# A change to a kernel

A Trainium2 kernel in raw Bass. Each change is traced through the code before it is run; then its result is given, and at the end why.

## The inputs

From the reference program:

~~~python
D_MODEL = 1024
BATCH = 1
SEQ = 512
DEPTH = 1
D_MIX = D_MODEL
D_REC = D_MIX // 2
D_ATT = D_MIX - D_REC
N_LRU_BLOCKS = 8
LRU_BLOCK = D_REC // N_LRU_BLOCKS
LRU_C = 8.0
CONV_WIDTH = 4
HEAD_DIM = 64
N_HEADS = D_ATT // HEAD_DIM
DILATED_PATTERNS = ((128, 1), (512, 4), (2048, 16))
ROPE_THETA = 10000.0
NORM_EPS = 1e-6
NEG_INF = -1e30
D_IN_PROJ = 2 * D_REC + 4 * D_ATT
SPLIT_IDX = (D_REC, 2 * D_REC, 2 * D_REC + D_ATT, 2 * D_REC + 2 * D_ATT, 2 * D_REC + 3 * D_ATT)
GRID_W = 64
CTX_LEN = 256
N_BRANCH = 3
BRANCH_WIDTH = D_MODEL // 2
POOL_WINDOWS = (2, 4, 8, 16)
POOL_GROUPS = len(POOL_WINDOWS)
POOL_GROUP_DIM = BRANCH_WIDTH // POOL_GROUPS
DIFF_HEAD_DIM = 64
DIFF_HEADS = BRANCH_WIDTH // (2 * DIFF_HEAD_DIM)
DIFF_V_DIM = 2 * DIFF_HEAD_DIM
DIFF_QK_WIDTH = DIFF_HEADS * 2 * DIFF_HEAD_DIM
DIFF_V_WIDTH = DIFF_HEADS * DIFF_V_DIM
ROPE_AXIS_FREQS = DIFF_HEAD_DIM // 4
Q_BLOCK = 128
RWKV_HEAD = 64
RWKV_HEADS = BRANCH_WIDTH // RWKV_HEAD
DECAY_LORA = 64
def setup_inputs(seed=0):
    out = dict(first_inputs(seed))
    for name, value in second_inputs(seed + 1).items():
        if name != "x":
            out[name + "_2"] = value
    return out
def setup_inputs(seed=0):
    import zlib
    import numpy as np
    out = dict(_drawn_inputs(seed))
    spreads = {}
    factors = {'conv_b': 3.531,
     'b_rg_a': 8.0,
     'b_rg_x': 8.0,
     'norm1_g_2': 4.24,
     'norm2_g_2': 3.234,
     'pool_scale_2': 3.405,
     'q_norm_g_2': 8.0,
     'k_norm_g_2': 8.0,
     'lambda_qk_2': 4.548,
     'subln_g_2': 27.596,
     'decay_w2_2': 6.55,
     'aaa_a0_2': 2.711,
     'aaa_a2_2': 3.628,
     'k_k_2': 22.417,
     'k_a_2': 3.399,
     'gn_w_2': 43.028,
     'gn_b_2': 64.0}
    for name, (base, spread) in spreads.items():
        noise = np.random.default_rng([zlib.crc32(name.encode()), seed]).standard_normal(out[name].shape)
        drawn = base * np.exp(spread * noise) if base else spread * noise
        out[name] = jnp.asarray(drawn.astype(out[name].dtype))
    for name, factor in factors.items():
        out[name] = (out[name] * factor).astype(out[name].dtype)
    return out
~~~

## The kernel

This version passes the check below. Parts that the changes do not touch are left out, as marked.

~~~python
import math
from contextlib import ExitStack
import numpy as np
import concourse.bass as bass
from concourse import mybir
F = mybir.dt.float32
I32 = mybir.dt.int32
U32 = mybir.dt.uint32
ALU = mybir.AluOpType
ACT = mybir.ActivationFunctionType
AX = mybir.AxisListType.X
D = 1024
S = 512
CTX = 256
NP = 16
NO = 8
NB = NP + NO
ROUND = 12582912.0
KAPPA = math.exp(-0.5)
EPS = 1e-6
# ... lines 21 to 27 stand in the diff
    ("k_a", 4), ("r_k", 4), ("pscale", 4), ("b_mod", 16), ("npre", 8),
]
COLS = {}
_o = 0
# ... lines 32 to 35 left out
CONST_SPEC = [
    ("ident", 128), ("ones", 128), ("blk64", 128), ("perm1", 128), ("perm2", 128), ("tri", 128),
    ("selp", 36), ("invf", 1), ("sgn", 1), ("iota32", 32), ("grp32", 32), ("iota128", 128), ("ind", 32), ("pick", 3),
]
MASK_SPEC = [("lm0", 6 * 64), ("lm1", 6 * 64), ("si0", 128), ("si1", 128), ("rs0", 512), ("rs1", 512), ("id64", 64), ("rest", 448)]
ROPE_SPEC = [("cos2", 512), ("sin2", 512), ("cnt", 2048)]
# ... lines 42 to 47 left out
CONSTS, NCONST = offsets(CONST_SPEC)
# ... lines 49 to 60 left out
    def up(self, *name):
        self.n += 16
        self.at[name] = self.n
        return self.sem, 16
    def __getitem__(self, name):
        return self.sem, self.at.get(name if isinstance(name, tuple) else (name,), 0)
class Line:
# ... lines 68 to 72 left out
    def wait_ge(self, *tokens):
        for sem, value in tokens:
            if value > self.seen.get(id(sem), 0):
                self.seen[id(sem)] = value
                self.e.wait_ge(sem, value)
    def then_inc(self, *name):
        if not self.chain:
            self.ins.then_inc(self.sem, 1)
            self.n += 1
        assert self.dry or self.at[name] == self.n, name
        assert not self.dry or name not in self.at, name
        self.at[name] = self.n
        return self
    def mark(self, *name):
        self.at[name] = self.n
    def last(self):
        return self.sem, self.n
# ... lines 90 to 101 left out
    def dma(self, out, in_, signal):
        self.e.dma_start(out, in_).then_inc(*signal)
    def gather(self, out, src, idx, signal):
        self.e.indirect_dma_start(out, None, src, bass.IndirectOffsetOnAxis(ap=idx, axis=0)).then_inc(*signal)
    def scatter(self, dst, idx, src, signal):
        self.e.indirect_dma_start(dst, bass.IndirectOffsetOnAxis(ap=idx, axis=0), src, None).then_inc(*signal)
    def tt(self, out, a, b, op):
        self.begins()
        return self.ends(self.e.tensor_tensor(out, a, b, op))
    def ts(self, out, a, s1, s2, op0, op1=None):
        self.begins()
        if s2 is None:
            return self.ends(self.e.tensor_scalar(out, a, s1, None, op0))
        return self.ends(self.e.tensor_scalar(out, a, s1, s2, op0, op1))
    def stt(self, out, a, s, b, op0, op1):
        self.begins()
        return self.ends(self.e.scalar_tensor_tensor(out=out, in0=a, scalar=s, in1=b, op0=op0, op1=op1))
    def cp(self, out, a):
        self.begins()
        return self.ends(self.e.tensor_copy(out, a))
# ... lines 122 to 127 left out
    def red(self, out, a, op, negate=None):
        self.begins()
        return self.ends(self.e.tensor_reduce(out, a, AX, op, negate=negate))
    def pred(self, out, mask, a):
        self.begins()
        return self.ends(self.e.copy_predicated(out, mask, a))
# ... lines 134 to 136 left out
    def scan(self, out, d0, d1):
        self.begins()
        return self.ends(self.e.tensor_tensor_scan(out, d0, d1, 0.0, ALU.mult, ALU.add))
# ... lines 140 to 148 left out
    def mm(self, out, lhs, rhs, start, stop):
        return self.ends(self.e.matmul(out, lhs, rhs, start=start, stop=stop))
# ... lines 151 to 154 left out
        self.tile, self.place, self.freed = tile, {}, {}
# ... lines 156 to 158 left out
    def take(self, ring, *name):
        i = self.turn.get(ring, 0)
        self.turn[ring] = i + 1
        banks = ring[i % len(ring)]
        banks = banks if isinstance(banks, tuple) else (banks,)
        tokens = [t for b in banks if self.who[b] is not None for t in self.freed.get(self.who[b], ())]
        for b in banks:
            self.who[b] = name
        if len(banks) == 1:
            self.place[name] = self.tile[:, banks[0], :]
        else:
            self.place[name] = self.tile[:, banks[0]:banks[-1] + 1, :].rearrange("p a b -> p (a b)")
        return tokens
    def __getitem__(self, name):
        return self.place[name if isinstance(name, tuple) else (name,)]
    def free(self, token, *name):
        self.freed[name] = (token,)
# ... lines 176 to 190 left out
    def get(self, w, dt=None, **dims):
        a = self.t[:, self.top:self.top + w]
        self.top += w
        assert self.top <= self.n, (self.top, self.n)
        if dt is not None:
            a = a.bitcast(dt)
        if dims:
            names = " ".join(dims)
            a = a.rearrange(f"p ({names}) -> p {names}", **dims)
        return a
def bc(ap, n):
    return ap.unsqueeze(2).broadcast_to([128, ap.shape[1], n])
def bm(ap, n):
    return ap.unsqueeze(1).broadcast_to([128, n, ap.shape[1]])
ALL8 = (0, 1, 2, 3, 4, 5, 6, 7)
# ... lines 206 to 215 left out
class Stream:
    def __init__(self, bufs, counts, order):
        self.bufs, self.counts = bufs, counts
        self.slot = {c: n % len(bufs) for n, c in enumerate(order)}
        self.before = {c: order[n - len(bufs)] for n, c in enumerate(order) if n >= len(bufs)}
# ... lines 221 to 224 left out
    def landed(self, c):
        return self.count(c)["w", c]
MAIN_CHUNKS = [0, 1, 2, 3, 6, 7, 8, 9, 10, 11, 4, 5, *range(14, 24), 12, 13, 24, 25, *range(26, 34), *range(40, 45)]
# ... lines 228 to 238 left out
def build(nc, T_):
# ... lines 240 to 242 left out
    mods2 = internal("mods2", (2, 6144))
# ... lines 244 to 253 left out
    fdv = fd.rearrange("(t p) d -> p t d", p=128)
    ctx = ExitStack()
    with ctx:
# ... lines 257 to 260 left out
        T, V, A, G, Y = Line(sem("s_pe"), False), Line(sem("s_dve"), True), Line(sem("s_act"), True), \
            Line(sem("s_pool"), True), Line(sem("s_sp"), False)
        ps = Psum(PSUM)
        counts = []
        def dma(name):
            counts.append(Count(sem("d_" + name)))
            return counts[-1]
# ... lines 268 to 272 left out
        d_xb, d_re0, d_re1, d_rt, d_fd, d_rc = [
            dma(n) for n in ("xb", "re0", "re1", "rt", "fd", "rc")]
        d_xg, d_yo = [dma("xg0"), dma("xg1")], [dma("yo0"), dma("yo1")]
# ... lines 276 to 280 left out
        ar = Arena(A_, NCOL)
        wbufs = [ar.get(4096) for _ in range(3)]
        W = Stream(wbufs, [dma(f"w{i}") for i in range(3)], MAIN_CHUNKS)
        cst, par, eps = ar.get(NCONST), ar.get(NPARAM), ar.get(4)
        cs, lamc, iov, iovn = ar.get(256, k=8, v=32), ar.get(1), ar.get(16, I32), ar.get(1, I32)
        C = {n: cst[:, a:b] for n, (a, b) in CONSTS.items()}
        P = {n: par[:, a:b] for n, (a, b) in COLS.items()}
        ident, ones = C["ident"], C["ones"]
        mark0 = ar.top
        X, HT = ar.get(4096, t=4, d=1024), ar.get(4096, k=8, s=512)
# ... lines 291 to 317 left out
        ar.top = base + 2048
# ... lines 319 to 335 left out
        ar.top = mark2
# ... lines 337 to 347 left out
        ar.top = mark4
        GW, GBi, B2 = W2.rearrange("p (m s) -> p m s", m=4), A2.rearrange("p (m s) -> p m s", m=4), R
        def place(first, w, **dims):
            for r in (*first, ar):
                if r.top + w <= r.n:
                    return r.get(w, **dims)
            raise AssertionError("no room")
# ... lines 355 to 357 left out
        class Rec:
# ... lines 359 to 383 left out
            def part(self, t, n, c):
                return (R[:, :, 128 * (c - 2):128 * (c - 1)], K[:, :, c4(c)], KK[:, :, c4(c)])[t] if n == 0 else self.own[t]
        c4 = lambda n: slice(128 * n, 128 * n + 128)
        recs = [Rec(d) for d in range(2)]
        GO, GP3 = ar.get(512), [ar.get(512, k=4, n=128) for _ in range(3)]
        b01_top = mark2 + 10240 + SMALL + 8192
        assert b01_top >= mark4
        ar.top = b01_top
        B01, MG = ar.get(4096, b=2, m=4, s=512), ar.get(4096, m=8, s=512)
        gt = [HT[:, i, :] for i in range(8)]
        early = W.buf(42)[:, 0:2048].rearrange("p (m s) -> p m s", m=4)
        br = [early, B01[:, 1], B2]
        ar.top = mark2 + 10240
# ... lines 397 to 405 stand in the diff
        OVi, OVx, cnt, ov, o1, onesr = [ar.get(32) for _ in range(6)]
        EID, EB = ar.get(16), ar.get(32)
        SUM = ar.get(160, t=5, e=32)
        DI, TOK, IDX = ar.get(8, I32, t=4, e=2), ar.get(4, I32), ar.get(NB, I32)
        keep = ar.top
        assert keep == mark2 + 10240 + SMALL, keep - mark2 - 10240
        rowA, gs2, sh2, n2 = [ar.get(1024) for _ in range(4)]
        sq3 = n2
        WRT = ar.get(288, k=8, e=36)
        assert ar.top <= mk_top
        ar.top = mark2 + 2048
        ht3 = [ar.get(1024) for _ in range(4)]
        tt_ = [ar.get(512) for _ in range(2)]
        ar.top = mark2 + 8192
        YO = [ar.get(1024) for _ in range(2)]
        ar.top = keep
# ... lines 422 to 424 left out
        rest += [ar.get(4096), HT.rearrange("p k s -> p (k s)")]
        ar.top = mark2
# ... lines 427 to 430 left out
        rowC = ar.get(1024)
# ... lines 432 to 436 left out
        WE = Stream(ebufs, [dma(f"we{i}") for i in range(8)], used(NP))
# ... lines 438 to 441 left out
        wk = lambda c: W.buf(c).rearrange("p (k n) -> p k n", k=8)
        wq = lambda c: W.buf(c).rearrange("p (k n) -> p k n", k=4)
        q4 = lambda b: b.rearrange("p (q s) -> p q s", q=4)
        def load(c):
            if c in W.before:
                Y.wait_ge(T["w", W.before[c]])
# ... lines 448 to 452 left out
        def modulation_row(j):
            T.wait_ge(V["cs"], W.landed(j), *ps.take(ALL8, "mr", j))
# ... lines 455 to 457 left out
        def modulation_columns(j):
            T.wait_ge(A["mr", j], d_cst["cst"], *ps.take(ALL8, "mc", j))
# ... lines 460 to 463 left out
        def turn8(name, n, h, ring):
            for half in range(2):
                T.wait_ge(*ps.take(ring, name, n, half))
                b = ps[name, n, half]
                for q in range(4):
                    T.tr(b[:, c4(q)], h[:, c4(4 * half + q)], ident)
                T.then_inc(name, n, half)
        def turn8_act(name, n, dst, i):
            A.wait_ge(T[name, n, 0])
            A.act(dst[:, 0:4, c4(i)], q4(ps[name, n, 0]), ACT.Copy).then_inc(name, n, 0)
            ps.free(A.last(), name, n, 0)
        def turn8_dve(name, n, dst, i):
            V.wait_ge(T[name, n, 1])
            V.cp(dst[:, 4:8, c4(i)], q4(ps[name, n, 1])).then_inc(name, n, 1)
            ps.free(V.last(), name, n, 1)
# ... lines 479 to 525 left out
        def pre_vector():
# ... lines 527 to 541 left out
            for i in range(4):
                V.ts(ht1[i], X[:, i, :], small1[:, 24 + i:25 + i], None, ALU.mult).then_inc("n1", i)
# ... lines 544 to 547 left out
            for j in (2, 3):
                columns(j)
                o = mods[:, 4 * j:4 * j + 4]
                V.stt(o, o, 1.0, P["npre"][:, 4 * j - 8:4 * j - 4], ALU.add, ALU.mult).then_inc("gmod", j)
# ... lines 552 to 561 left out
        def proj1_tensor():
            def rotate(c, m):
                yield
                T.wait_ge(V["raw1", c, m], *ps.take(ALL8, "rot1", c, m))
                T.mm(ps["rot1", c, m], C["perm1"], tm[m % 2], True, True).then_inc("rot1", c, m)
            late = Late()
            T.wait_ge(A["ht"], V["ht"])
            for c, m in PROJ1:
                T.wait_ge(W.landed(c), *ps.take(ALL8, "p1", c, m))
# ... lines 571 to 600 left out
        def proj1_vector():
            def rotate(c, m):
# ... lines 603 to 605 left out
                V.cp(raw, b).then_inc("raw1", c, m)
# ... lines 607 to 646 left out
        def ada_tensor(j, q, ring):
            c, M = ada_chunk(j), ada_m(j)
            if q < 2:
                if q == 0:
                    T.wait_ge(W.landed(c), *ps.take(ring, "ada", j))
# ... lines 652 to 687 left out
        def lru_tensor(x):
            m = (x - 2) // 7
            if x % 7 == 2 and m < 4:
                for j in range(2):
                    T.wait_ge(V["xc", m], d_wbd["wbd"], *ps.take(ABANK, "gate", m, j))
                    T.mm(ps["gate", m, j], wbd[:, c4(4 * j + m)], XC[:, m, :], True, True).then_inc("gate", m, j)
            if x in (30, 31):
                if x == 30:
                    T.wait_ge(*ps.take(ABANK, "rs"))
                for m in (2 * x - 60, 2 * x - 59):
                    T.wait_ge(A["rsq", m])
                    T.mm(ps["rs"], ones, tm[m % 2], m == 0, m == 3).then_inc("rs", m)
# ... lines 700 to 742 left out
        def lru_vector(x):
# ... lines 744 to 758 left out
            if x % 7 == 5 and 0 <= m < 4:
                V.stt(tm[3], tm[3], 2.0, tm[4], ALU.mult, ALU.mult).then_inc("ms", m)
# ... lines 761 to 775 left out
        def att_tensor():
            def scores(x):
# ... lines 778 to 780 left out
                T.mm(ps["s1", x][:, 0:n], QT[hb:hb + 64, m, c4(i)], KT[hb:hb + 64, m, 0:n], True, True).then_inc("s1", x)
# ... lines 782 to 784 left out
            for x in range(len(IT1) + 3):
# ... lines 786 to 798 left out
                if 0 <= x - 3 < len(IT1):
                    i, h = IT1[x - 3]
                    if h == 0:
                        T.wait_ge(*ps.take(OBANK, "o1", i))
# ... lines 803 to 843 left out
        def att_vector():
            def gated(i):
                V.wait_ge(T["yt", i])
                V.cp(YBT[:, :, c4(i)], q4(ps["yt", i])).then_inc("ybt", i)
                ps.free(V.last(), "yt", i)
            V.wait_ge(d_lnc["lnc"], d_na["na"])
            for x in range(len(IT1) + 3):
                if x < len(IT1):
# ... lines 852 to 858 left out
                    V.red(st1[:, 56 + x % 3:57 + x % 3], s[:, 0:n], ALU.max, negate=True).then_inc("m1", x)
# ... lines 860 to 862 left out
                if 0 <= x - 3 < len(IT1) and IT1[x - 3][1] == 7:
# ... lines 864 to 876 left out
                    V.stt(y, y, st1[:, 48 + i:49 + i], nbb, ALU.mult, ALU.mult).then_inc("yb", i)
# ... lines 878 to 899 left out
        def out1_tensor():
            T.wait_ge(V["yan"])
            for i in range(4):
                for hf in range(2):
                    T.wait_ge(W.landed(12 + hf), V["ybt", i], *ps.take(ALL8, "mix", i, hf))
# ... lines 905 to 946 left out
        def out1_vector():
# ... lines 948 to 957 left out
            for i in range(4):
# ... lines 959 to 962 left out
                V.cp(mx[:, 512:1024], ps["mix", i, 1]).then_inc("mix", i)
# ... lines 964 to 967 left out
                V.tt(X[:, i, :], X[:, i, :], mx, ALU.add).then_inc("x1", i)
# ... lines 969 to 998 left out
        def proj2_tensor():
            def pooled(m):
                yield
                T.wait_ge(V["pool", m], d_tb["sub"], *ps.take(ALL8, "pw", m))
                T.mm(ps["pw", m], PW[:, m, :], pt[(m + 1) % 2][:, 0:512], True, True).then_inc("pw", m)
            def normed(n, m):
                yield
                w = wide(n)
                T.wait_ge(A["sq", n, m], *ps.take(ALL8, "bs", n, m))
                T.mm(ps["bs", n, m][:, 0:w], C["blk64"], sq_of[n](m), True, True).then_inc("bs", n, m)
                if n != "kc":
                    yield
                    T.wait_ge(V["nrm", n, m], *ps.take(ALL8, "rot2", n, m))
                    T.mm(ps["rot2", n, m], C["perm2"], raw_of[n](m), True, True).then_inc("rot2", n, m)
            late = Late()
            T.wait_ge(*ht_ready())
            for n, m in TILES2:
                c = CHUNK2[n]
                T.wait_ge(W.landed(c), *ps.take(ALL8, "p2", n, m))
# ... lines 1018 to 1029 left out
        def proj2_scalar():
            def normed(n, m):
# ... lines 1032 to 1040 left out
                A.act(sq_of[n](m), ps["bs", n, m][:, 0:w], ACT.Sqrt, bias=eps[:, 0:1], scale=1.0 / 64).then_inc("rt", n, m)
# ... lines 1042 to 1123 left out
            def out(i):
                T.wait_ge(V["yd", i], *ps.take(XBANK, "tb", i))
                for q in range(4):
                    T.tr(ps["tb", i][:, c4(q)], ATN[i % 2][:, c4(q)], ident)
                T.then_inc("tb", i)
# ... lines 1129 to 1187 left out
            def out(i):
                V.wait_ge(T["tb", i])
                V.cp(B1[:, :, c4(i)], q4(ps["tb", i])).then_inc("b1", i)
                ps.free(V.last(), "tb", i)
# ... lines 1192 to 1241 left out
        def proj3_tensor():
            def values(fi):
                for hf in range(2):
                    T.wait_ge(V["sh", fi], *ps.take(ALL8, "vt", fi, hf))
# ... lines 1246 to 1250 left out
            def keys(m):
                for hf, (o, n) in enumerate(((0, 512), (512, 256))):
                    T.wait_ge(A["kq", m], *ps.take(ALL8, "kb", m, hf))
                    T.mm(ps["kb", m, hf][:, 0:n], C["blk64"], kt[m % 2][:, o:o + n], True, True).then_inc("kb", m, hf)
# ... lines 1255 to 1257 left out
            for c, m, fi in TILES3:
                T.wait_ge(W.landed(c))
                w = wk(c)
                if has_c(fi):
                    T.wait_ge(*ps.take(ALL8, "p3c", fi))
# ... lines 1263 to 1265 left out
                T.wait_ge(*ps.take(ALL8, "p3", fi))
# ... lines 1267 to 1369 left out
        def rec_order():
            def slot(n):
# ... lines 1372 to 1437 left out
        def finish_tensor(c, ring, wait):
# ... lines 1439 to 1442 left out
            T.mm(ps["fg", c], SG[:, c4(i)], G2, True, True).then_inc("fg", c)
# ... lines 1444 to 1450 left out
        def finish_scalar(c, st, wait):
# ... lines 1452 to 1457 left out
            A.act(B2[:, :, c4(c - 2)], q4(ps["ft", c]), ACT.Copy).then_inc("b2", c)
            ps.free(A.last(), "ft", c)
            yield
        def finish_vector(d, n, c, q_, st, y_done):
# ... lines 1462 to 1471 left out
            V.red(st[:, 8:16], q3, ALU.add).then_inc("fv", c)
# ... lines 1473 to 1688 left out
        def rec_vector(step, d, n, h_, fin):
# ... lines 1690 to 1692 left out
            flat = lambda a: a.rearrange("p m s -> p (m s)")
            if step == "p2":
# ... lines 1695 to 1698 left out
                V.scan(L[:, back], MM["rs%d" % d][:, back], sig[:, back]).then_inc("ls", d, n)
# ... lines 1700 to 1774 left out
            elif step == "m":
# ... lines 1776 to 1779 left out
                if i < 12:
                    V.tt(B.MP[i % 4], m4(ps["x0", d, n, h_][:, 256:512]), B.MP[(i - 1) % 4], ALU.add)
                    ps.free(V.last(), "x0", d, n, h_)
                    V.tt(B.MP[i % 4], B.MP[i % 4], bc(B.DD[n % 3][:, :, B.halves[h_]], 64), ALU.mult).then_inc("mp", d, i)
# ... lines 1784 to 1796 left out
        def merge_sync():
# ... lines 1798 to 1804 left out
            for j in range(8, 24):
                Y.wait_ge(V["mg", *GJ[j - 8]])
# ... lines 1807 to 1814 left out
        def merge_gpsimd():
            G.wait_ge(T["lu", 0, 5, 5], V["tu", 0, 5])
            G.dma(early.rearrange("p m s -> p (m s)"), brd[0], d_re0.up("b0"))
            for c in (40, 41):
                if c == 41:
                    G.wait_ge(*rend(0), *rend(1))
                G.wait_ge(T["w", W.before[c]])
# ... lines 1822 to 1830 left out
        def merge_tensor(last):
            for n, m in GJ:
                cb = 40 + n
                T.wait_ge(d_b4[n]["w"] if n < 2 else W.landed(cb), *ps.take(BRBANK, "br", n, m))
# ... lines 1835 to 1845 left out
        def merge_scalar(last):
            A.wait_ge(*rend(0), *rend(1))
            for j, (n, m) in enumerate(GJ):
# ... lines 1849 to 1852 left out
                if (n, m) == (1, 7):
                    A.mark("br0")
        def merge_vector(last):
            V.wait_ge(*rend(0), *rend(1))
            for j, (n, m) in enumerate(GJ):
                if (n, m) == (2, 0):
                    V.mark("br0")
                    V.wait_ge(T["br0"], A["br0"])
                    V.zero(onesr, value=1.0)
                    V.zero(GP, value=-3.0e38)
                    V.zero(SUM[:, 0, :])
                    V.zero(LE, value=-3.0e38)
                    V.wait_ge(d_rt["tok"])
                    V.cp(TOKF, TOK)
                    V.stt(gs2, gs2, 1.0, n2, ALU.add, ALU.mult)
                gg = gt[j % 8]
                V.wait_ge(A["sgt", n, m], T["br", n, m])
                if n == 0:
                    V.tt(MG[:, m, :], gg, ps["br", n, m], ALU.mult)
                    ps.free(V.last(), "br", n, m)
                else:
                    V.tt(gg, gg, ps["br", n, m], ALU.mult)
                    ps.free(V.last(), "br", n, m)
                    V.tt(MG[:, m, :], MG[:, m, :], gg, ALU.add)
# ... lines 1877 to 2014 stand in the diff
            V.tt(dif.unsqueeze(2), TV[:, :, 1:2], TV[:, :, 0:1], ALU.subtract).then_inc("dif")
            V.wait_ge(A["exd"])
            V.ts(g1_, exd, 1.0, None, ALU.add)
            V.rec(g1_, g1_)
            V.tt(g1_, g1_, pg, ALU.mult)
# ... lines 2020 to 2035 stand in the diff
            for n, (p, q) in enumerate(used(NP)):
                Y.wait_ge(free[n] if n < 8 else T["we", WE.before[p, q]])
                chunk = 45 + 3 * (p + NP * (q % 2)) + q // 2
                Y.dma(WE.buf((p, q)), T_["w"][chunk], WE.count((p, q)).up("w", (p, q)))
        def expert_turn_tensor(T, ps, p, xg):
            T.wait_ge(xg)
            for half_ in range(2):
                T.wait_ge(*ps.take(ALL8, "tn", p, half_))
                for q in range(4):
                    T.tr(ps["tn", p, half_][:, c4(q)], XG[p % 2][:, c4(4 * half_ + q)], ident)
                T.then_inc("tn", p, half_)
        def expert_enter_tensor(T, V, ps, p, j, W_):
            w = [W_.buf((p, 2 * j + s)).rearrange("p (k n) -> p k n", k=8) for s in range(2)]
            T.wait_ge(W_.landed((p, 2 * j)), W_.landed((p, 2 * j + 1)), V["xt", p, 1], *ps.take(ALL8, "en", p, j))
# ... lines 2050 to 2054 left out
            for q in (2 * j, 2 * j + 1):
                T.mark("we", (p, q))
        def expert_back_tensor(T, V, ps, p):
            T.wait_ge(V["ac", p], *ps.take(ALL8, "eb", p))
            for q in range(4):
                T.tr(ps["eb", p][:, c4(q)], AC[p % 2][:, c4(q)], ident)
            T.then_inc("eb", p)
        def expert_leave_tensor(T, A, ps, p, W_):
            w = [W_.buf((p, 4 + s)).rearrange("p (k n) -> p k n", k=4) for s in range(2)]
            T.wait_ge(W_.landed((p, 4)), W_.landed((p, 5)), A["act", p])
            for hf in range(2):
                T.wait_ge(*ps.take(ALL8, "dn", p, hf))
                for k in range(4):
                    for s in range(2):
                        r = slice(64 * s, 64 * s + 64)
                        T.mm(ps["dn", p, hf][r, :], ACT_T[p % 2][:, k, r], w[s][:, k, hf * 512:(hf + 1) * 512], k == 0, k == 3)
# ... lines 2071 to 2077 stand in the diff
                    expert_enter_tensor(T, V, ps, p, 0, W_)
                if p >= 1:
                    expert_back_tensor(T, V, ps, p - 1)
                if p < n:
# ... lines 2082 to 2090 stand in the diff
                    if p > 1:
                        V.wait_ge(T["en", p - 2, 1])
                    V.cp(XT[p % 2][:, 4 * half_:4 * half_ + 4, :], q4(ps["tn", p, half_])).then_inc("xt", p, half_)
                    ps.free(V.last(), "tn", p, half_)
            turn(0)
            for p in range(n + 1):
                if p < n:
                    V.wait_ge(A["sg", p])
                    V.tt(SGm[p % 2], SGm[p % 2], ps["en", p, 0], ALU.mult)
                    ps.free(V.last(), "en", p, 0)
                    V.wait_ge(T["en", p, 1])
                    if p > 1:
                        V.wait_ge(T["eb", p - 2])
                    V.tt(AC[p % 2], SGm[p % 2], ps["en", p, 1], ALU.mult).then_inc("ac", p)
# ... lines 2105 to 2110 stand in the diff
                    A.wait_ge(T["en", p, 0])
                    if p > 1:
                        A.wait_ge(V["ac", p - 2])
                    A.act(SGm[p % 2], ps["en", p, 0], ACT.Sigmoid).then_inc("sg", p)
# ... lines 2115 to 2128 left out
        end6 = lambda: (T["end6"], V["end6"], A["end6"], G["end6"], d_yo[0]["yo", NP - 2], d_yo[1]["yo", NP - 1])
# ... lines 2130 to 2146 left out
        def over_gpsimd(e):
# ... lines 2148 to 2152 left out
            G.wait_ge(oT["end"], oV["end"], oA["end"], d_yoo[0]["yo", NO - 2], d_yoo[1]["yo", NO - 1])
# ... lines 2154 to 2161 left out
        def over_scalar(e):
# ... lines 2163 to 2165 left out
            oA.wait_ge(d_yoo[0]["yo", NO - 2], d_yoo[1]["yo", NO - 1])
        tV, tA, tG = Line(sem("t_dve"), True), Line(sem("t_act"), True), Line(sem("t_pool"), True)
        def tail_gpsimd():
# ... lines 2169 to 2172 left out
            for i in (0, 2):
                tG.wait_ge(tV["y", i])
                tG.tt(X[:, i, :], X[:, i, :], y12[i][0], ALU.add).then_inc("x3", i)
        def tail_scalar():
            for i in range(4):
                tA.wait_ge(d_y12[i][1], V["gate"])
                tA.act(y12[i][0], y12[i][0], ACT.Identity, scale=Gg[:, i, 0:1]).then_inc("y", i)
        def tail_vector():
            tV.wait_ge(d_rc["rowC"])
            for i in range(4):
# ... lines 2183 to 2185 left out
                tV.tt(b0, b0, rowC, ALU.mult).then_inc("y", i)
                if i % 2:
                    tV.tt(X[:, i, :], X[:, i, :], b0, ALU.add).then_inc("x3", i)
# ... lines 2189 to 2193 left out
        def fork(e, over, *lines):
            for n in lines:
                n.begin(e, False)
            lines[0].wait_ge(V["iov"])
            r = e.value_load(iovn[0:1, 0:1], min_val=0, max_val=2 * NO)
            with e.If(r > 0):
                over(e)
        def tensor_program(e):
# ... lines 2202 to 2212 left out
            for i, step in enumerate(ORDER):
                rec_tensor(*step, fin)
                for _ in range(GATE_STEPS[i]):
# ... lines 2216 to 2222 stand in the diff
                over_tensor(None)
            else:
                fork(e, over_tensor, oT)
        def vector_program(e):
# ... lines 2227 to 2235 left out
            fin = {}
            V.wait_ge(*end4())
            for step in ORDER:
# ... lines 2239 to 2245 stand in the diff
                over_vector(None)
            else:
                fork(e, over_vector, oV)
            tV.begin(e, e is None)
            tail_vector()
        def scalar_program(e):
# ... lines 2252 to 2261 left out
            for i, step in enumerate(ORDER):
# ... lines 2263 to 2267 left out
            experts_scalar(T, V, A, ps, NP, 0, d_yo)
            A.mark("end6")
# ... lines 2270 to 2276 left out
        def gpsimd_program(e):
# ... lines 2278 to 2280 left out
            out1_gpsimd()
            proj2_gpsimd()
            diff_gpsimd()
# ... lines 2284 to 2289 stand in the diff
                over_gpsimd(None)
            else:
                seen = dict(G.seen)
                G.wait_ge(V["iov"])
                r = e.value_load(iovn[0:1, 0:1], min_val=0, max_val=2 * NO)
# ... lines 2295 to 2299 left out
        def sync_program(e):
# ... lines 2301 to 2312 left out
            else:
                seen = dict(Y.seen)
                Y.wait_ge(V["iov"])
# ... lines 2316 to 2419 left out
        before = (t < s) if d == 0 else (t > s)
# ... lines 2421 to 2423 left out
def rope_constants():
# ... lines 2425 to 2431 left out
    cnt = []
# ... lines 2433 to 2473 left out
~~~

## The check

Each version is built for the chip and then run in the instruction-level simulator with its race detector on. The run must end, and the outputs must be finite and agree with the reference within bounds. A version can fail by a data race, a semaphore race, a deadlock, NaN or inf, wrong values, a read of memory that it has not written, or a refusal by the build. The simulator fills memory that was never written with NaN and refuses most reads of bytes that still belong to an earlier tile. The race detector takes semaphore waits and drains, with what follows from them, as order. Queue order serves between TensorE's matmuls and transposes, except in the row-tile case below; on another engine it does not order a compute instruction's write after an earlier compute instruction's read, whatever the distance. It also counts as data races, when nothing orders them, two engines on one PSUM bank and 32-partition quadrant, reads included; two matmuls from different row tiles of one tiling mode into one bank and quadrant; and two Pool instructions in which different Q7 cores both read or both write the same 16 partitions, the cores being counted from each operand's start partition. A wait on an engine's compute instruction covers its earlier compute instructions. Most reads of SBUF or PSUM bytes last written under another tensor's name are refused, padding included.

## Change 1, to the kernel above

~~~diff
--- before.py
+++ after.py
@@ -21,7 +21,7 @@
 GN_EPS = 64e-5
 NCOL = 53100
 WOVEN = 14
-SMALL = 1972
+SMALL = 1868
 COL_SPEC = [
     ("c", 8), ("c2", 8), ("cc", 8), ("conv_w", 16), ("conv_b", 4), ("b_a", 4), ("b_x", 4), ("lam", 4),
     ("norm_rec", 4), ("qn", 1), ("kn", 1), ("mu0", 15), ("mu1", 15), ("w0", 8), ("a0", 8), ("k_k", 4),
@@ -397,9 +397,10 @@
         GP, GM = [ar.get(32, t=4, e=8) for _ in range(2)]
         GI, TIx = [ar.get(32, U32, t=4, e=8) for _ in range(2)]
         TV = ar.get(32, t=4, e=8)
-        RT = ar.get(4 * 36, t=4, e=36)
-        EQ, LE, E1, E2, IN, RK, Q_, QP, DM = [ar.get(128, t=4, e=32) for _ in range(9)]
-        EF, DF, Gg, PT = [ar.get(8, t=4, e=2) for _ in range(4)]
+        EQ, LE, IN, RK, Q_, QP, DM = [ar.get(128, t=4, e=32) for _ in range(7)]
+        E12 = ar.get(256, t=4, j=2, e=32)
+        E1, E2 = E12[:, :, 0, :], E12[:, :, 1, :]
+        EF, DF, Gg, PT, R12, P12, Q12, H64, COL = [ar.get(8, t=4, e=2) for _ in range(9)]
         TOKF = ar.get(4)
         grp, sm_, pg, dif, exd, g1_, g2_ = [ar.get(4) for _ in range(7)]
         gex = ar.get(16, t=4, e=4)
@@ -1877,138 +1878,145 @@
                 V.then_inc("mg", n, m)
                 for g in last:
                     next(g, None)
-        at_row = lambda i, j: tt_[j][:, c4(i)]
-        in_pair = lambda i, j: (Q_, QP)[j].rearrange("p t e -> p (t e)")[:, NB * i:NB * i + NB]
+        at_row = lambda i, j: rowC[:, 512 * j + 128 * i:512 * j + 128 * i + 128]
+        in_pair = lambda i, j: (Q_, QP)[j].rearrange("p t e -> p (t e)")[:, NP * i:NP * i + NP]
+        in_over = lambda i, j: (Q_, QP)[j].rearrange("p t e -> p (t e)")[:, NO * i:NO * i + NO]
+        SIX, RANK, SLOT = (0, 1, 2, 3, 4, 5), (6,), (7,)
         def route_tensor():
-            T.wait_ge(V["mg", 2, 7])
+            def out(i, hf):
+                T.wait_ge(W.landed(43 + hf), *ps.take(SIX, "ow", i, hf))
+                for k in range(8):
+                    T.mm(ps["ow", i, hf], MG[:, k, c4(i)], wk(43 + hf)[:, k, :], k == 0, k == 7)
+                T.then_inc("ow", i, hf)
+                if i == 3:
+                    T.mark("w", 43 + hf)
+            def logits(i):
+                T.wait_ge(A["f4", i, 0], V["f4", i, 1], d_rt["wr"], *ps.take(SIX, "rt", i))
+                for k in range(8):
+                    T.mm(ps["rt", i][:, 0:36], HT[:, k, c4(i)], WRT[:, k, :], k == 0, k == 7)
+                T.then_inc("rt", i)
+            def rank(i):
+                T.wait_ge(V["in", i], *ps.take(RANK, "rank", i))
+                T.mm(ps["rank", i][:, 0:32], C["tri"], IN[:, i, :], True, False)
+                T.mm(ps["rank", i][:, 0:32], ones, SUM[:, i, :], False, True).then_inc("rank", i)
+            def slots(i):
+                for j in range(2):
+                    T.wait_ge(V["slot", i, j])
+                    T.mm(ps["slots"][:, 0:NP], at_row(i, j), in_pair(i, j), (i, j) == (0, 0), (i, j) == (3, 1))
+            T.wait_ge(V["mg", 2, 7], *ps.take(SLOT, "slots"))
             for i in range(5):
                 if i < 4:
-                    for hf in range(2):
-                        T.wait_ge(W.landed(43 + hf), *ps.take(ALL8, "ow", i, hf))
-                        for k in range(8):
-                            T.mm(ps["ow", i, hf], MG[:, k, c4(i)], wk(43 + hf)[:, k, :], k == 0, k == 7)
-                        T.then_inc("ow", i, hf)
-                        if i == 3:
-                            T.mark("w", 43 + hf)
+                    out(i, 0)
+                if i > 1:
+                    rank(i - 2)
                 if i:
                     T.wait_ge(V["h3", i - 1])
-                    turn8("f4", i - 1, ht3[i - 1], ALL8)
-                    T.wait_ge(A["f4", i - 1, 0], V["f4", i - 1, 1], d_rt["wr"], *ps.take(ALL8, "rt", i - 1))
-                    for k in range(8):
-                        T.mm(ps["rt", i - 1][:, 0:36], HT[:, k, c4(i - 1)], WRT[:, k, :], k == 0, k == 7)
-                    T.then_inc("rt", i - 1)
-            T.wait_ge(V["in"], *ps.take(ALL8, "rank"))
-            b, flat = ps["rank"], lambda a: a.rearrange("p t e -> p (t e)")
-            T.mm(b[:, 0:128], C["tri"], flat(IN), True, False)
-            T.mm(b[:, 0:128], ones, flat(SUM[:, 0:4, :]), False, True)
-            T.mm(b[:, 128:160], ones, SUM[:, 4, :], True, True).then_inc("rank")
-            T.wait_ge(*ps.take(ALL8, "slots"))
-            for i in range(4):
-                for j in range(2):
-                    T.wait_ge(V["slot", i, j])
-                    T.mm(ps["slots"][:, 0:NB], at_row(i, j), in_pair(i, j), (i, j) == (0, 0), (i, j) == (3, 1))
+                    turn8("f4", i - 1, ht3[i - 1], SIX)
+                if i < 4:
+                    out(i, 1)
+                if i > 1:
+                    slots(i - 2)
+                if i:
+                    logits(i - 1)
+            rank(3)
+            slots(3)
             T.then_inc("slots")
+            T.wait_ge(*ps.take(RANK, "cnt"))
+            T.mm(ps["cnt"][:, 0:32], ones, SUM[:, 4, :], True, True).then_inc("cnt")
             T.mark("end5")
+        def over_slots_tensor(p):
+            if p == 12:
+                T.wait_ge(*ps.take(ALL8, "slots2"))
+                for i in range(4):
+                    for j in range(2):
+                        T.wait_ge(V["slot2", i, j])
+                        T.mm(ps["slots2"][:, 0:NO], at_row(i, j), in_over(i, j), (i, j) == (0, 0), (i, j) == (3, 1))
+                T.then_inc("slots2")
         def route_scalar():
             ss = small
             for i in range(5):
+                if i:
+                    turn8_act("f4", i - 1, HT, i - 1)
                 if i < 4:
                     A.wait_ge(V["x2", i])
                     A.act(sq3, X[:, i, :], ACT.Square, accum_out=ss[:, i:i + 1])
                     A.act(ss[:, 8 + i:9 + i], ss[:, i:i + 1], ACT.Sqrt, bias=eps[:, 0:1], scale=1.0 / D).then_inc("ss", i)
-                    A.wait_ge(V["h3", i])
-                    A.dma(fdv[:, i, :], ht3[i], d_fd.up(i))
-                if i:
-                    turn8_act("f4", i - 1, HT, i - 1)
             A.wait_ge(V["gex"])
             A.act(gex, gex, ACT.Exp).then_inc("gex")
             A.wait_ge(V["dif"])
             A.act(exd, dif, ACT.Exp).then_inc("exd")
             A.mark("end5")
+        def route_gpsimd():
+            for i in range(4):
+                G.wait_ge(V["h3", i])
+                G.dma(fdv[:, i, :], ht3[i], d_fd.up(i))
         def route_vector():
             ss = small
-            def route(i):
-                turn8_dve("f4", i, HT, i)
+            def out(i, hf):
+                xs = X[:, i, hf * 512:(hf + 1) * 512]
+                V.wait_ge(T["ow", i, hf])
+                V.tt(tt_[hf], ps["ow", i, hf], rowA[:, hf * 512:(hf + 1) * 512], ALU.mult)
+                ps.free(V.last(), "ow", i, hf)
+                V.wait_ge(d_xb["x"])
+                V.tt(xs, xs, tt_[hf], ALU.add)
+            def group(i):
                 V.wait_ge(T["rt", i])
-                V.cp(RT[:, i, :], ps["rt", i][:, 0:36])
-                ps.free(V.last(), "rt", i)
-                V.cp(GP[:, i, 0:4], RT[:, i, 0:4])
+                V.cp(GP[:, i, 0:4], ps["rt", i][:, 0:4])
                 V.max8(GM[:, i, :], GP[:, i, :])
                 V.index8(GI[:, i, :], GM[:, i, :], GP[:, i, :])
                 V.cp(grp[:, i:i + 1], GI[:, i, 0:1])
                 V.ts(EQ[:, i, :], C["grp32"], grp[:, i:i + 1], None, ALU.is_equal)
-                V.pred(LE[:, i, :], EQ[:, i, :].bitcast(U32), RT[:, i, 4:36])
+                V.pred(LE[:, i, :], EQ[:, i, :].bitcast(U32), ps["rt", i][:, 4:36])
+                ps.free(V.last(), "rt", i)
+            def expert(i):
                 V.max8(TV[:, i, :], LE[:, i, :])
                 V.index8(TIx[:, i, :], TV[:, i, :], LE[:, i, :])
                 V.cp(EF[:, i, :], TIx[:, i, 0:2])
                 V.ts(E1[:, i, :], C["iota32"], EF[:, i, 0:1], None, ALU.is_equal)
                 V.ts(E2[:, i, :], C["iota32"], EF[:, i, 1:2], None, ALU.is_equal)
                 V.tt(IN[:, i, :], E1[:, i, :], E2[:, i, :], ALU.add)
-                V.tt(SUM[:, i + 1, :], SUM[:, i, :], IN[:, i, :], ALU.add)
+                V.tt(SUM[:, i + 1, :], SUM[:, i, :], IN[:, i, :], ALU.add).then_inc("in", i)
+                V.ts(H64[:, i, :], EF[:, i, :], NP - 0.5, 64.0, ALU.is_ge, ALU.mult)
+                V.stt(COL[:, i, :], H64[:, i, :], -NP / 64.0, EF[:, i, :], ALU.mult, ALU.add)
+                for j in range(2):
+                    V.ts(in_pair(i, j), C["iota32"][:, 0:NP], COL[:, i, j:j + 1], TOKF[:, i:i + 1], ALU.is_equal, ALU.mult)
+            def place(i):
+                V.wait_ge(T["rank", i])
+                b, prod = ps["rank", i][:, 0:32], DM.rearrange("p (a j) e -> p a j e", a=2)[:, i % 2]
+                V.tt(prod, E12[:, i], bm(b, 2), ALU.mult)
+                V.red(R12[:, i, :].unsqueeze(2), prod, ALU.add)
+                V.ts(Q12[:, i, :], R12[:, i, :], 63.5, 1000.0, ALU.is_ge, ALU.mult)
+                V.tt(Q12[:, i, :], Q12[:, i, :], H64[:, i, :], ALU.add)
+                V.tt(P12[:, i, :], Q12[:, i, :], R12[:, i, :], ALU.add)
+                for j in range(2):
+                    V.ts(at_row(i, j), C["iota128"], P12[:, i, j:j + 1], None, ALU.is_equal).then_inc("slot", i, j)
+                V.cp(RK[:, i, :], b)
+                ps.free(V.last(), "rank", i)
             for i in range(5):
                 if i < 4:
-                    for hf in range(2):
-                        xs = X[:, i, hf * 512:(hf + 1) * 512]
-                        V.wait_ge(T["ow", i, hf])
-                        V.tt(tt_[hf], ps["ow", i, hf], rowA[:, hf * 512:(hf + 1) * 512], ALU.mult)
-                        ps.free(V.last(), "ow", i, hf)
-                        V.wait_ge(d_xb["x"])
-                        V.tt(xs, xs, tt_[hf], ALU.add)
+                    out(i, 0)
+                if i > 1:
+                    place(i - 2)
+                if i:
+                    turn8_dve("f4", i - 1, HT, i - 1)
+                if i < 4:
+                    out(i, 1)
                     V.then_inc("x2", i)
+                if i:
+                    group(i - 1)
+                if i < 4:
                     V.wait_ge(A["ss", i])
                     V.rec(ss[:, 16 + i:17 + i], ss[:, 8 + i:9 + i])
                     V.stt(ht3[i], X[:, i, :], ss[:, 16 + i:17 + i], gs2, ALU.mult, ALU.mult)
                     V.tt(ht3[i], ht3[i], sh2, ALU.add).then_inc("h3", i)
                 if i:
-                    route(i - 1)
-            V.then_inc("in")
-            V.wait_ge(T["rank"])
-            V.cp(RK, ps["rank"][:, 0:128].rearrange("p (t e) -> p t e", t=4))
-            V.cp(cnt, ps["rank"][:, 128:160])
-            ps.free(V.last(), "rank")
-            V.ts(ov, cnt, -32.5, 1.0 / 64, ALU.add, ALU.mult)
-            V.ts(ov, ov, ROUND, None, ALU.add)
-            V.ts(ov, ov, -ROUND, 0.0, ALU.add, ALU.max)
-            V.scan(OVi, onesr, ov)
-            V.tt(OVx, OVi, ov, ALU.subtract)
-            V.ts(QP, RK, 63.5, None, ALU.is_ge)
-            V.ts(Q_, RK, -31.5, 1.0 / 64, ALU.add, ALU.mult)
-            V.ts(Q_, Q_, ROUND, None, ALU.add)
-            V.ts(Q_, Q_, -ROUND, None, ALU.add)
-            V.stt(RK, Q_, -64.0, RK, ALU.mult, ALU.add)
-            V.ts(EB, C["iota32"], NP - 0.5, 64.0 * NB - NP, ALU.is_ge, ALU.mult)
-            V.tt(EB, EB, C["iota32"], ALU.add)
-            V.tt(DM, Q_, bm(OVx, 4), ALU.add)
-            V.ts(IN, DM, NO + 0.5, 64.0 * NB - NO, ALU.is_ge, ALU.mult)
-            V.tt(DM, DM, IN, ALU.add)
-            V.stt(DM, DM, NP - 1.0, bm(EB, 4), ALU.add, ALU.subtract)
-            V.tt(DM, DM, QP, ALU.mult)
-            V.tt(DM, DM, bm(EB, 4), ALU.add)
-            V.stt(DM, RK, float(NB), DM, ALU.mult, ALU.add)
-            for j, E_ in enumerate((E1, E2)):
-                V.tt(E_, E_, DM, ALU.mult)
-                V.red(DF[:, :, j:j + 1], E_, ALU.add)
-            V.cp(DI, DF)
-            V.ts(PT, DF, 0.5 - 0.5 * NB, 1.0 / NB, ALU.add, ALU.mult)
-            V.ts(PT, PT, ROUND, None, ALU.add)
-            V.ts(PT, PT, -ROUND, None, ALU.add)
-            V.stt(DF, PT, -float(NB), DF, ALU.mult, ALU.add)
-            for i in range(4):
-                for j in range(2):
-                    V.ts(at_row(i, j), C["iota128"], PT[:, i, j:j + 1], None, ALU.is_equal)
-                    V.ts(in_pair(i, j), C["iota32"][:, 0:NB], DF[:, i, j:j + 1], TOKF[:, i:i + 1], ALU.is_equal, ALU.mult)
-                    V.then_inc("slot", i, j)
+                    expert(i - 1)
+            place(3)
             V.wait_ge(T["slots"])
-            V.cp(IDX, ps["slots"][:, 0:NB]).then_inc("idx")
+            V.cp(IDX[:, 0:NP], ps["slots"][:, 0:NP]).then_inc("idx")
             ps.free(V.last(), "slots")
-            V.cp(iovn, OVi[:, 31:32])
-            for j in range(2 * NO):
-                V.ts(o1, OVi, j + 0.5, None, ALU.is_le)
-                V.red(EID[:, j:j + 1], o1, ALU.add)
-            V.ts(EID, EID, 31.0, None, ALU.min)
-            V.cp(iov, EID).then_inc("iov")
             V.ts(pg.unsqueeze(2), GM[:, :, 0:1], -1.0, None, ALU.mult)
-            V.tt(gex, RT[:, :, 0:4], bc(pg, 4), ALU.add).then_inc("gex")
+            V.tt(gex, GP[:, :, 0:4], bc(pg, 4), ALU.add).then_inc("gex")
             V.wait_ge(A["gex"])
             V.red(sm_, gex, ALU.add)
             V.rec(pg, sm_)
@@ -2020,16 +2028,71 @@
             V.tt(g2_, g1_, exd, ALU.mult)
             V.cp(Gg[:, :, 0], g1_)
             V.cp(Gg[:, :, 1], g2_).then_inc("gate")
+            V.wait_ge(T["cnt"])
+            V.cp(cnt, ps["cnt"][:, 0:32])
+            ps.free(V.last(), "cnt")
             V.mark("end5")
+        def over_slots_vector():
+            V.ts(ov, cnt, -32.5, 1.0 / 64, ALU.add, ALU.mult)
+            V.ts(ov, ov, ROUND, None, ALU.add)
+            V.ts(ov, ov, -ROUND, 0.0, ALU.add, ALU.max)
+            V.scan(OVi, onesr, ov)
+            V.tt(OVx, OVi, ov, ALU.subtract)
+            yield
+            V.cp(iovn, OVi[:, 31:32])
+            for j in range(2 * NO):
+                V.ts(o1, OVi, j + 0.5, None, ALU.is_le)
+                V.red(EID[:, j:j + 1], o1, ALU.add)
+                if j % 4 == 3:
+                    yield
+            V.ts(EID, EID, 31.0, None, ALU.min)
+            V.cp(iov, EID).then_inc("iov")
+            V.ts(QP, RK, 63.5, None, ALU.is_ge)
+            V.ts(Q_, RK, -31.5, 1.0 / 64, ALU.add, ALU.mult)
+            V.ts(Q_, Q_, ROUND, None, ALU.add)
+            V.ts(Q_, Q_, -ROUND, None, ALU.add)
+            V.stt(RK, Q_, -64.0, RK, ALU.mult, ALU.add)
+            yield
+            V.ts(EB, C["iota32"], NP - 0.5, 64.0 * NB - NP, ALU.is_ge, ALU.mult)
+            V.tt(EB, EB, C["iota32"], ALU.add)
+            V.tt(DM, Q_, bm(OVx, 4), ALU.add)
+            V.ts(IN, DM, NO + 0.5, 64.0 * NB - NO, ALU.is_ge, ALU.mult)
+            V.tt(DM, DM, IN, ALU.add)
+            V.stt(DM, DM, NP - 1.0, bm(EB, 4), ALU.add, ALU.subtract)
+            V.tt(DM, DM, QP, ALU.mult)
+            yield
+            V.tt(DM, DM, bm(EB, 4), ALU.add)
+            V.stt(DM, RK, float(NB), DM, ALU.mult, ALU.add)
+            for j, E_ in enumerate((E1, E2)):
+                V.tt(E_, E_, DM, ALU.mult)
+                V.red(DF[:, :, j:j + 1], E_, ALU.add)
+            V.cp(DI, DF)
+            yield
+            V.ts(PT, DF, 0.5 - 0.5 * NB, 1.0 / NB, ALU.add, ALU.mult)
+            V.ts(PT, PT, ROUND, None, ALU.add)
+            V.ts(PT, PT, -ROUND, None, ALU.add)
+            V.stt(DF, PT, -float(NB), DF, ALU.mult, ALU.add)
+            for i in range(4):
+                for j in range(2):
+                    V.ts(at_row(i, j), C["iota128"], PT[:, i, j:j + 1], None, ALU.is_equal)
+                    V.ts(in_over(i, j), C["iota32"][:, NP:NB], DF[:, i, j:j + 1], TOKF[:, i:i + 1], ALU.is_equal, ALU.mult)
+                    V.then_inc("slot2", i, j)
+                if i % 2:
+                    yield
+            yield
+            V.wait_ge(T["slots2"])
+            V.cp(IDX[:, NP:NB], ps["slots2"][:, 0:NO])
+            V.mark("idx2")
+            ps.free(V.last(), "slots2")
         end5 = lambda: (T["end5"], V["end5"], A["end5"], d_fd[3], d_y0["y0"])
         def experts_gpsimd():
             G.wait_ge(V["idx"], d_fd[3])
             for p in range(NP):
                 if p > 1:
                     G.wait_ge(T["tn", p - 2, 1])
-                if p == 2:
-                    G.dma(rowC, mods2[0, 5120:6144].partition_broadcast(128), d_rc.up("rowC"))
                 G.gather(XG[p % 2], fd, IDX[:, p:p + 1], d_xg[p % 2].up("xg", p))
+            G.wait_ge(T["slots2"])
+            G.dma(rowC, mods2[0, 5120:6144].partition_broadcast(128), d_rc.up("rowC"))
         def experts_sync():
             free = [T["w", MAIN_CHUNKS[-3]], T["w", 41], T["w", MAIN_CHUNKS[-2]], T["w", MAIN_CHUNKS[-1]],
                     T["rt", 3], T["rt", 3], T["ow", 3, 1], T["rt", 3]]
@@ -2071,7 +2134,7 @@
                 T.then_inc("dn", p, hf)
             for q in (4, 5):
                 T.mark("we", (p, q))
-        def experts_tensor(T, V, A, ps, W_, xg, n):
+        def experts_tensor(T, V, A, ps, W_, xg, n, over_slots=lambda p: None):
             expert_turn_tensor(T, ps, 0, xg[0]["xg", 0])
             for p in range(n + 1):
                 if p < n:
@@ -2082,9 +2145,10 @@
                     expert_enter_tensor(T, V, ps, p, 1, W_)
                 if p + 1 < n:
                     expert_turn_tensor(T, ps, p + 1, xg[(p + 1) % 2]["xg", p + 1])
+                over_slots(p)
                 if p >= 1:
                     expert_leave_tensor(T, A, ps, p - 1, W_)
-        def experts_vector(T, V, A, ps, n):
+        def experts_vector(T, V, A, ps, n, over_slots=iter(())):
             def turn(p):
                 for half_ in range(2):
                     V.wait_ge(T["tn", p, half_])
@@ -2105,6 +2169,8 @@
                     ps.free(V.last(), "en", p, 1)
                 if p + 1 < n:
                     turn(p + 1)
+                if p:
+                    next(over_slots, None)
         def experts_scalar(T, V, A, ps, n, first, yo):
             for p in range(n + 1):
                 if p < n:
@@ -2216,7 +2282,7 @@
                     next(gates)
             merge_tensor([fin[0, 5], fin[1, 5]])
             route_tensor()
-            experts_tensor(T, V, A, ps, WE, d_xg, NP)
+            experts_tensor(T, V, A, ps, WE, d_xg, NP, over_slots_tensor)
             T.mark("end6")
             if e is None:
                 oT.begin(None, True)
@@ -2239,7 +2305,7 @@
                 rec_vector(*step, fin)
             merge_vector([fin[0, 5], fin[1, 5]])
             route_vector()
-            experts_vector(T, V, A, ps, NP)
+            experts_vector(T, V, A, ps, NP, over_slots_vector())
             V.mark("end6")
             if e is None:
                 oV.begin(None, True)
@@ -2284,6 +2350,7 @@
             proj3_gpsimd()
             rec_gpsimd()
             merge_gpsimd()
+            route_gpsimd()
             experts_gpsimd()
             G.mark("end6")
             if e is None:
~~~

### Trace

1. The hunks in order.
- `SMALL` goes from 1972 to 1868. `keep`, the buffers after it and `b01_top` move down 104 columns.
- `RT` is gone. `E1, E2` become views of `E12`. `R12, P12, Q12, H64, COL` are new, 8 columns each.
- `at_row` moves from `tt_` to `rowC`. `in_pair` narrows to NP columns and `in_over` is new. Rings `SIX`, `RANK`, `SLOT` are banks 0-5, 6 and 7.
- `route_tensor` interleaves out, rank, transposes, slots and logits. `over_slots_tensor` is new.
- `route_scalar` loses the `fd` stores, which `route_gpsimd` takes over.
- `route_vector` ranks per tile. Overflow work moves into the generator `over_slots_vector`.
- `experts_gpsimd` loads `rowC` last, after `T["slots2"]`. The expert loops gain the hooks, and the programs pass them.

2. Space. `RT` gives back 144. Nine tiles of 128 become 7*128 + 256, which is unchanged. Four tiles of 8 become nine, +40. Net -104, and 1972 - 104 = 1868, so `assert keep == mark2 + 10240 + SMALL` holds. `assert b01_top >= mark4` loses 104 columns of slack, and `mark4` is set in omitted lines. `assert ar.top <= mk_top` only gets easier if `mk_top` is fixed. Nothing printed makes either fail.

3. Does `rowC` overlap live routing tiles? `at_row(3, 1)` ends at 512 + 384 + 128 = 1024, its exact width. The lines between `ar.top = mark2` and `rowC` are left out. The used tiles XG (2048), XT (2048), SGm, AC and ACT_T (1024 each) add up to 7168. That puts `rowC` at mark2+7168..8192, after `tt_` (6144..7168) and before `YO` (8192). This is an inference from sizes, and nothing printed contradicts it.

4. PSUM rings. "slots" holds bank 7 from the first line of `route_tensor`. Its start flag is set only at (0,0). The Trainium skill's PSUM page says a first matmul clears bits across its whole 2 KiB bank. Could another group wipe the partial sum? Everything between uses banks 0-5 or 6, so no. "rank" reopens bank 6 for each tile with True then False, after `ps.free(V.last(), "rank", i)`. "cnt" takes bank 6 after rank 3 is freed. V reads bank 6 only after `T["rank", i]`, and bank 7 only after `T["slots"]`. No two engines meet in a bank.

5. Waits, first trips.
- T i=0: ow00, ow01. V i=0: both outs, x2, `A["ss", 0]`, h3 0.
- T i=1: ow10, wait h3 0, f4 0, ow11, logits 0. V i=1: out10, f4 copy, out11, x2, group 0, h3 1, expert 0 ("in" 0). A does `turn8_act` 0 before waiting for x2 1, matching T's order.
- T i=2: ow20, rank 0 (needs "in" 0, signalled in V i=1), h3 1, f4 1, ow21, slots 0 (needs place 0), logits 1. V i=2: out20, place 0, f4 copy, out21, group 1, h3 2, expert 1. Place 0 precedes out21, and T's slots 0 follows ow21, so there is no cycle.

6. Last trip. T i=4: rank 2, f4 3, slots 2, logits 3, then rank 3, slots 3, cnt. V: place 2, f4 copy, group 3, expert 3, place 3, wait slots, gates, wait cnt. Ring `SIX` gets ow00 ow01 ow10 f4 f4 ow11, then rt0 in bank 0, ow20 in bank 1, and so on up to ow30 in bank 0. ow30 needs rt0 freed, which group 0 did in V i=1. No deadlock.

7. Values. `H64` is 64 for experts 16 and up. `COL` = EF - 16 there. `P12` = rank + H64, plus 1000 at rank 64 or more, which matches no `iota128`. The old path had `EB` = e + 64*24 - 16, so quotient rank + 64 and remainder e - 16: the same row and column. The old overflow entries went to columns 16 and up, which `in_over` compares with `iota32[:, 16:24]`. Row and column agree.

8. Shapes. `E12[:, i]` is [128,2,32], `bm(b, 2)` the same, and `prod`, `DM` split (2,2), also [128,2,32]. The reduce writes [128,2,1]. Each instruction has one PSUM input, which VectorE may read. `V.pred` takes PSUM data beside an SBUF mask. `gex` now reads `GP[:, :, 0:4]`, filled by `V.cp` in `group`.

9. Overwrites. The generator writes `QP`, `Q_` and `at_row` that T read for "slots"; V waited on `T["slots"]`. It writes `IN` that T read for ranks; `place` waited on each `T["rank", i]`. `SUM[:, 4]` is read by cnt and not rewritten. `RK` is filled by four copies in `place` before use.

10. Generator count. Yields: 1 after OVx, 4 in the j loop, then after RK, after the QP product and after DI (8), i=1 (9), i=3 (10), the bare one (11). V advances once for each p from 1 to 16, so slot2 finishes at p=10 and the twelfth call at p=12 waits `T["slots2"]`. T issues that at p=12 after turn 13, and V also reaches its call after turn 13. "slots2" gets its own bank, freed in that call. The eighth take after it is in p=13, so it does not block. All 12 segments run within 16 calls.

11. Pool. Gather 15 needs `T["tn", 13, 1]`, issued at T's p=12 before slots2. Then G waits `T["slots2"]` and loads `rowC`; V's writes and T's reads of `at_row` lie behind that wait. `tail_vector` waits `d_rc["rowC"]`.

12. `fd` stores on G: each waits h3 i. `d_fd[3]` is 64, the sum of all four, so no partial completions can satisfy it. The gathers wait for it, and XT overwrites `ht3` only after a gather. Closed.

13. Does anyone read the later results too soon? `IDX[:, 16:24]` and `DI` are now written during the experts. The over and gather starts are partly omitted, but `end6` contains `V["end6"]`, and the last expert stores follow V's p=15 work, hence DI. V's late IDX write is in columns no primary gather reads. `iovn` precedes `V["iov"]`, which `fork` waits on.

14. Weight buffers guarded by `T["rt", 3]`: rowA, gs2, sh2, sq3 and WRT are last used before logits 3 completes, through h3 3 and f4 3. Later T work reads only the small tiles, constants and `rowC`.

15. No fault was found. The riskiest new access is the second use of `at_row` in `rowC` beside the late `rowC` load, closed by `G.wait_ge(T["slots2"])` and `V.wait_ge(T["slots"])`. Doubt remains over the omitted layout lines. The forecast is a pass.

Verdict before the run: it passes the check (chance of passing: 84 in 100).

### Result

The version passed the check.

## Why change 1 passed

A near version deadlocked:

~~~text
DeadlockException: Deadlock detected!
simulate(): machine quiescent with 13 timeline(s) still parked — deadlock:
  Core 0: PE waits for DVE, DVE waits for PE.
  The program has branches, so an instruction said to be still to come may never run.
  Core 0: PE is stuck at I-6577 (Matmult, kernel.py:152): s_dve (Sem101) is 1247 and must be >= 1251. DVE I-11270 (TensorTensor, kernel.py:110) would add 1, but comes 1 instruction after I-11269, where DVE is stuck; 137 more instructions would add to it.
[cut]
~~~

From that version to this one:

~~~diff
--- before.py
+++ after.py
@@ -2029,9 +2029,9 @@
             V.cp(Gg[:, :, 0], g1_)
             V.cp(Gg[:, :, 1], g2_).then_inc("gate")
-            V.mark("end5")
-        def over_slots_vector():
             V.wait_ge(T["cnt"])
             V.cp(cnt, ps["cnt"][:, 0:32])
             ps.free(V.last(), "cnt")
+            V.mark("end5")
+        def over_slots_vector():
             V.ts(ov, cnt, -32.5, 1.0 / 64, ALU.add, ALU.mult)
             V.ts(ov, ov, ROUND, None, ALU.add)
~~~

The fragile place is bank 6, which `*ps.take(RANK, "cnt")` occupies just before T enters the experts. There every take walks `ALL8`, so one of T's first eight takes lands on bank 6 and must wait for the token of `ps.free(V.last(), "cnt")`. Those eight are two for turn 0, `en 0,0`, `en 0,1`, two for turn 1, `en 1,0` and `eb 0`. The rule is the code's own: `take` returns the previous owner's free token.

In this version V waits `T["cnt"]`, copies and frees before `V.mark("end5")`, hence before `experts_vector`. T issues the count matmul before the experts, so both proceed.

In the near version the copy and free sat in the generator. Its first `next(over_slots, None)` comes at p = 1, after `turn(2)`. V would first need `T["en", 1, 0]`, `T["en", 1, 1]` and `T["tn", 2, ...]`. `en 1,1` and the turn 2 takes follow all eight, wherever the ring starts, so T is already blocked on the free and V never reaches it. The message agrees: PE at a Matmult needs `s_dve` 1251 and finds 1247, while DVE is stuck one instruction before a TensorTensor that would add 1. The message does not name the free that the awaited value stands for, but the count fits. With V stuck at the wait for `T["en", 1, 1]`, the product into AC, the two copies of turn 2 and the copy of "cnt" are the next four additions, and they take 1247 to 1251.

On a chip. No chip run of this version is shown, and a pass in the simulator leaves that open.

The trace in hindsight. The forecast was right. Step 4 came nearest: it followed "cnt" into bank 6 after rank 3 was freed, but did not ask who frees "cnt" before the `ALL8` takes return to bank 6. Step 6 says "No deadlock" for the route loops only, and step 10 checks ring reuse for "slots2" alone; its eighth later take, `dn 12,0`, recounts correctly. Step 15 named the `rowC` reuse as the riskiest access, while the near version broke at the free of "cnt". Step 3 rested on inferred layout, and steps 2, 12 and 13 partly on left-out lines; the pass settles those doubts for the simulator.

To carry over. When a bank moves from a private ring to a shared one, count the consumer's takes until the ring returns to it, and check that the freeing engine reaches its free without needing any work behind that take, especially when the free sits in a deferred generator.
